# A change to a kernel

A Trainium2 kernel in Tile. Each change is traced through the code before it is run; then its result is given, and at the end why.

## The inputs

From the reference program:

~~~python
D_MODEL = 1024
BATCH = 1
SEQ = 512
DEPTH = 2
DEC_BATCH = 8
DEC_SEQ = 1
PAST_LEN = 2048
PAGE_SIZE = 128
N_A_LAYERS = DEPTH // 2
N_B_LAYERS = DEPTH - N_A_LAYERS
HEAD_DIM = 64
N_HEADS = D_MODEL // HEAD_DIM
N_KV_HEADS = 4
GROUP = N_HEADS // N_KV_HEADS
ROT_DIM = HEAD_DIM // 4
ROPE_THETA = 500000.0
WINDOW = 128
BLOCK = 128
CONV_WIDTH = 3
FFN_HIDDEN = -(-8 * D_MODEL // (3 * 256)) * 256
PLE_DIM = 256
RMS_EPS = 1e-6
NEG_INF = -1e30
kernel_name = "yoco_shortconv_swa_sink_decoder_step"
_drawn_inputs = setup_inputs
def setup_inputs(seed: int = 0) -> dict:
    key = jax.random.key(seed)
    ks = iter(jax.random.split(key, 40))
    f32 = jnp.float32
    def nrm(shape, scale):
        return jax.random.normal(next(ks), shape, f32) * scale
    w_buf = min(WINDOW, PAST_LEN)
    qw = N_HEADS * HEAD_DIM
    kvw = N_KV_HEADS * HEAD_DIM
    return {
        "x_prompt": nrm((BATCH, SEQ, D_MODEL), 1.0),
        "x_sample": nrm((DEC_BATCH, DEC_SEQ, D_MODEL), 1.0),
        "state_conv": nrm((N_A_LAYERS, DEC_BATCH, CONV_WIDTH - 1, D_MODEL), 1.0),
        "cache_k_win": nrm((DEC_BATCH, w_buf, N_KV_HEADS, HEAD_DIM), 1.0),
        "cache_v_win": nrm((DEC_BATCH, w_buf, N_KV_HEADS, HEAD_DIM), 1.0),
        "p_prompt": nrm((DEPTH, BATCH, SEQ, PLE_DIM), 1.0),
        "p_sample": nrm((DEPTH, DEC_BATCH, DEC_SEQ, PLE_DIM), 1.0),
        "norm_mix_g": 1.0 + nrm((DEPTH, D_MODEL), 0.02),
        "norm_ffn_g": 1.0 + nrm((DEPTH, D_MODEL), 0.02),
        "norm_ple_g": 1.0 + nrm((DEPTH, D_MODEL), 0.02),
        "kv_norm_g": 1.0 + nrm((D_MODEL,), 0.02),
        "final_norm_g": 1.0 + nrm((D_MODEL,), 0.02),
        "conv_w_in": nrm((N_A_LAYERS, D_MODEL, 3 * D_MODEL), D_MODEL ** -0.5),
        "conv_w": nrm((N_A_LAYERS, CONV_WIDTH, D_MODEL), CONV_WIDTH ** -0.5),
        "conv_w_out": nrm((N_A_LAYERS, D_MODEL, D_MODEL), D_MODEL ** -0.5),
        "w_k": nrm((D_MODEL, kvw), D_MODEL ** -0.5),
        "w_v": nrm((D_MODEL, kvw), D_MODEL ** -0.5),
        "w_q": nrm((N_B_LAYERS, D_MODEL, qw), D_MODEL ** -0.5),
        "sinks": nrm((N_B_LAYERS, N_HEADS), 0.5),
        "w_o": nrm((N_B_LAYERS, qw, D_MODEL), qw ** -0.5),
        "ffn_w_gate": nrm((DEPTH, D_MODEL, FFN_HIDDEN), D_MODEL ** -0.5),
        "ffn_w_up": nrm((DEPTH, D_MODEL, FFN_HIDDEN), D_MODEL ** -0.5),
        "ffn_w_down": nrm((DEPTH, FFN_HIDDEN, D_MODEL), FFN_HIDDEN ** -0.5),
        "ple_w_proj": nrm((DEPTH, PLE_DIM, D_MODEL), PLE_DIM ** -0.5),
        "ple_w_gate": nrm((DEPTH, D_MODEL, D_MODEL), D_MODEL ** -0.5),
    }
def setup_inputs(seed=0):
    import zlib
    import numpy as np
    out = dict(_drawn_inputs(seed))
    spreads = {}
    factors = {'norm_ffn_g': 3.933,
     'norm_ple_g': 64.0,
     'kv_norm_g': 8.374,
     'final_norm_g': 7.779,
     'sinks': 24.807}
    for name, (base, spread) in spreads.items():
        noise = np.random.default_rng([zlib.crc32(name.encode()), seed]).standard_normal(out[name].shape)
        drawn = base * np.exp(spread * noise) if base else spread * noise
        out[name] = __import__('jax').numpy.asarray(drawn.astype(out[name].dtype))
    for name, factor in factors.items():
        out[name] = (out[name] * factor).astype(out[name].dtype)
    return out
~~~

## The kernel

This version passes the check below. Parts that the changes do not touch are left out, as marked.

~~~python
from contextlib import ExitStack
import numpy as np
import concourse.bacc as bacc
import concourse.bass as bass
import concourse.tile as tile
from concourse import mybir
from concourse.bass_utils import run_bass_kernel_spmd
F32 = mybir.dt.float32
F32R = mybir.dt.float32r
I32 = mybir.dt.int32
BF16 = mybir.dt.bfloat16
AF = mybir.ActivationFunctionType
ALU = mybir.AluOpType
AX = mybir.AxisListType
D = 1024
S = 512
NB = 8
T = S + NB
TH = T // 2
KD = D // 128
FF = 2816
MF = FF // 128
NP = 4
ND = (MF - NP) // 2
PLE = 256
KP = PLE // 128
HD = 64
NH = 16
NKV = 4
GR = NH // NKV
WIN = 128
PAST = 2048
ROT = 16
THETA = 500000.0
EPS = 1e-6
NEG = -1e30
WARM = 9
MID = 7
AHEAD = 7
FILL = ((1, 3, 1, 9), (1, 0, 0, 0), (0, 2, 2, 1), (0, 1, 0, 1),
# ... lines 41 to 44 left out
SAMPLE_AT = (12, 42)
N_MIX0, N_FFN0, N_PLE0, N_KV, N_MIX1, N_FFN1, N_PLE1, N_FIN = range(8)
def _program(nc, a, o):
    with tile.TileContext(nc) as tc, ExitStack() as ctx:
        cp = ctx.enter_context(tc.tile_pool(name="const", bufs=1))
        ap = ctx.enter_context(tc.tile_pool(name="acts", bufs=1))
        tp = ctx.enter_context(tc.tile_pool(name="temps", bufs=6))
        sp = ctx.enter_context(tc.tile_pool(name="small", bufs=4))
        wr = ctx.enter_context(tc.tile_pool(name="wraw", bufs=3))
        wp = ctx.enter_context(tc.tile_pool(name="wpair", bufs=4))
        pp = ctx.enter_context(tc.tile_pool(name="ps2", bufs=1, space=bass.MemoryType.PSUM))
        pq = ctx.enter_context(tc.tile_pool(name="ps1", bufs=1, space=bass.MemoryType.PSUM))
        V, A, G, TE = nc.vector, nc.scalar, nc.gpsimd, nc.tensor
        def const(name, shape):
            t = cp.tile(shape, F32, tag=name, name=name)
            nc.sync.dma_start(t, a[name])
            return t
        def temp(name, dt=F32, shape=None):
            return tp.tile(shape or [128, T], dt, tag="t", name=name)
        banks = {"tags": "ABC", "i": 0}
        def ps2(name):
            tags = banks["tags"]
            banks["i"] += 1
            return pp.tile([128, 2, 512], F32, tag=tags[banks["i"] % len(tags)], name=name)
        def ps1(name, shape=None):
            return pq.tile(shape or [128, 512], F32, tag="b", bufs=1, name=name)
        def halves(t):
            return t.rearrange("p (a c) -> p a c", a=2)
        def slot(tag, shape, dt, name):
            return ap.tile(shape, dt, tag=tag, name=name)
        warm = sp.tile([128, 1], F32, tag="warm", bufs=1, name="warm")
        G.memset(warm, 0.0)
        A.copy(warm, warm)
        def preload(func, after):
            t = sp.tile([128, 1], F32, tag="pre", name=f"pre{func.name}")
            A.activation(t, after[:, :1], func, scale=0.0)
# ... lines 81 to 85 left out
        h = [cp.tile([128, T], F32, tag=f"h{k}", name=f"h{k}") for k in range(KD)]
        nc.sync.dma_start(h[0], a["xT"][:, 0, :])
        gains = cp.tile([128, 8, KD], F32, tag="gains", name="gains")
        A.dma_start(gains, a["gains"])
        ones = cp.tile([128, 128], F32, tag="ones", name="ones")
        G.memset(ones, 1.0 / D)
        unit = cp.tile([128, 1], F32, tag="unit", name="unit")
        G.memset(unit, 1.0)
        g8 = cp.tile([128, KD], F32, tag="g8", name="g8")
        V.tensor_scalar(g8, gains[:, N_MIX1, :], HD ** -0.5, None, ALU.mult)
        def gain(n, k):
            return g8[:, k:k + 1] if n == N_MIX1 else gains[:, n, k:k + 1]
        def xpair(i, name):
            t = slot(f"X{i}", [128, 2, T], F32R, name)
            return t[:, 0, :], t[:, 1, :]
        DTAGS = ["E2", "E3", "E4", "E5", "E0", "E1"] + [f"D{i}" for i in range(3, 11)]
        def dpairs(n, first, name):
            out, i = [], first
            while len(out) < n:
                tag = DTAGS[i]
                i += 1
                w = 1 if tag[0] == "E" else 2
                t = slot(tag, [128, w, 2, T], F32R, f"{name}{tag}")
                out += [(t[:, q, 0, :], t[:, q, 1, :]) for q in range(w)]
            return out[:n]
        def split_to(pair, src):
            A.copy(pair[0], src)
            V.tensor_tensor(pair[1], src, pair[0].bitcast(F32), ALU.subtract)
        def prep(pair, n, k):
            A.mul(pair[0], h[k], gain(n, k))
            V.scalar_tensor_tensor(pair[1], h[k], gain(n, k), pair[0].bitcast(F32), ALU.mult, ALU.subtract)
        def wsplit(w, name, step=8, dst=None):
            kt = w.shape[1]
            res = []
            for k0 in range(0, kt, step):
                n = min(step, kt - k0)
                raw = wr.tile([128, 8, 128], F32, tag="raw", name=f"{name}r{k0}")
                nc.sync.dma_start(raw[:, :n], w[:, k0:k0 + n, :])
                for q0 in range(0, n, 4):
                    q = min(4, n - q0)
                    if dst is None:
                        pr = wp.tile([128, 2, 4, 128], F32R, tag="pair", name=f"{name}p{k0 + q0}")
                    else:
                        pr = dst[:, :, k0 + q0:k0 + q0 + q]
                    A.copy(pr[:, 0, :q], raw[:, q0:q0 + q])
                    V.tensor_tensor(pr[:, 1, :q], raw[:, q0:q0 + q], pr[:, 0, :q].bitcast(F32), ALU.subtract)
                    res += [(pr[:, 0, i, :], pr[:, 1, i, :]) for i in range(q)]
            return res
        def dense_k(ps, ws, xs, k):
            (wh, wl), (xh, xl) = ws[k], xs[k]
            for i, (l, r) in enumerate(((wh, xh), (wh, xl), (wl, xh))):
                for c in range(2):
                    TE.matmul(ps[:, c, :TH], l, r[:, c * TH:(c + 1) * TH],
                              start=(k == 0 and i == 0), stop=(k == len(ws) - 1 and i == 2))
        def dense(w, xs, name, mid=None, ws=None):
            ps = ps2(name)
            ws = ws or wsplit(w, name)
            for k in range(len(ws)):
                if mid and k in mid:
                    mid[k]()
                dense_k(ps, ws, xs, k)
            return ps[:, :, :TH]
        def to_sbuf(ps, name):
            t = temp(name)
            A.copy(halves(t), ps)
            return halves(t)
        def products(ps, ws, xs, cols, mid=None):
            n = len(ws)
            for k in range(n):
                if mid and k in mid:
                    mid[k]()
                (wh, wl), (xh, xl) = ws[k], xs[k]
                for i, (l, r) in enumerate(((wh, xh), (wh, xl), (wl, xh))):
                    TE.matmul(ps, l, r[:, cols], start=(k == 0 and i == 0), stop=(k == n - 1 and i == 2))
        class Norm:
            def __init__(self, name, cols=slice(0, T)):
                self.name, self.cols, self.n, self.sq = name, cols, 0, None
                self.w = cols.stop - cols.start
                self.acc = cp.tile([128, T], F32, tag="acc" if cols.start or self.w == T else "r2", name=f"acc{name}")
            def add(self, k, last=False):
                x, acc = h[k][:, self.cols], self.acc[:, :self.w]
                if last:
                    self.sq = temp(f"sq{self.name}{k}")[:, :self.w]
                    A.activation(self.sq, x, AF.Square)
                elif self.n == 0:
                    A.activation(acc, x, AF.Square)
                else:
                    sq = temp(f"sq{self.name}{k}")[:, :self.w]
                    A.activation(sq, x, AF.Square)
                    V.tensor_tensor(acc, acc, sq, ALU.add)
                self.n += 1
            def newton(self, x, yi, y, e):
                with tc.high_priority():
                    self.newton_(x, yi, y, e)
            def newton_(self, x, yi, y, e):
                V.tensor_scalar(yi, x.bitcast(I32), 1, None, ALU.logical_shift_right)
                V.tensor_scalar(y.bitcast(I32), yi, -1.0, 1597463007.0, ALU.mult, ALU.add)
                for _ in range(3):
                    V.scalar_tensor_tensor(e, y, -0.5, y, ALU.mult, ALU.mult)
                    V.tensor_tensor(e, e, x, ALU.mult)
                    V.scalar_tensor_tensor(y, e, 1.5, y, ALU.add, ALU.mult)
            def finish(self):
                nm_ = self.name
                x, yi, e = temp(f"x{nm_}"), temp(f"yi{nm_}", I32), temp(f"e{nm_}")
                self.r = cp.tile([128, T], F32, tag="r", name=f"r{nm_}")
                for c, tag in enumerate("ob"):
                    cols = slice(c * TH, (c + 1) * TH)
                    ms = pq.tile([128, 512], F32, tag=tag, name=f"ms{nm_}{c}")[:, :TH]
                    TE.matmul(ms, ones, self.acc[:, cols], start=True, stop=True)
                    V.tensor_scalar(x[:, cols], ms, EPS, None, ALU.add)
                self.newton(x, yi, self.r, e)
            def start(self):
# ... lines 198 to 205 left out
                x, yi, y, e = (sp.tile([128, 8], d, tag=f"n{i}", bufs=1, name=f"n{i}{nm_}")[:q, :nq]
# ... lines 207 to 209 left out
                self.yr = yr = sp.tile([128, 2, 8], F32R, tag="nr", bufs=1, name=f"nr{nm_}")
# ... lines 211 to 213 left out
            def spread(self):
                nm_, w, yr, at, q = self.name, self.w, self.yr, self.at, self.q
                nq = len(at)
                if w == T:
                    self.r = cp.tile([128, T], F32, tag="r", name=f"r{nm_}")
                for lo, hi, tag in ((0, min(nq, 4), "o"), (4, nq, "b")):
                    if hi <= lo:
                        continue
                    ps = pq.tile([128, 512], F32, tag=tag, name=f"rb{nm_}{lo}")
# ... lines 223 to 229 left out
                    else:
                        self.r = ps[:, :w]
        def resid(m, ps, norm, nid, pair):
            V.tensor_tensor(halves(h[m]), halves(h[m]), ps, ALU.add)
            after(m, norm, nid, pair)
        def after(m, norm, nids, pairs):
            norm.add(m)
            for nid, pr in zip(nids, pairs):
                prep(pr[m], nid, m)
# ... lines 239 to 243 left out
        def first_half(q, k0):
            raw, pr = first[q]
            nc.sync.dma_start(raw[:, k0:k0 + 4], a["w_in"][q, :, k0:k0 + 4, :])
            A.copy(pr[:, 0, k0:k0 + 4], raw[:, k0:k0 + 4])
            V.tensor_tensor(pr[:, 1, k0:k0 + 4], raw[:, k0:k0 + 4], pr[:, 0, k0:k0 + 4].bitcast(F32), ALU.subtract)
# ... lines 249 to 264 left out
        identr = cp.tile([128, 128], F32R, tag="identr", name="identr")
# ... lines 266 to 271 left out
        nsink = cp.tile([128, NH], F32, tag="nsink", name="nsink")
        V.tensor_scalar(nsink, sinkb, -1.0, None, ALU.mult)
        cs = cp.tile([128, KD, 2 + 2 * NB], F32, tag="cs", name="cs")
# ... lines 275 to 286 left out
        for j in range(KD):
            pc = pc1 if j == 1 else dense(a["w_in"][3 * j], cx, f"pc{j}") if j else None
            px_ = dense(a["w_in"][3 * j + 1], cx, f"px{j}") if j else None
            if j == 0:
                r = nm.r
                r2 = cp.tile([128, T], F32, tag="r2", name="r2")
# ... lines 293 to 315 left out
        def operands(i, nf):
            n = f"{i}"
            x1 = slot("D3", [128, 4, T], F32, f"xn1{n}")
            x2 = slot("DP", [128, 4, T], F32, f"xn2{n}")
            for k in range(KD):
                V.scalar_tensor_tensor((x1, x2)[k // 4][:, k % 4], h[k], gain((N_FFN0, N_FFN1)[i], k), nf.r,
                                       ALU.mult, ALU.mult)
                if k % 4 == 3:
                    yield
            b11, b12, b21, b22 = x1[:, :, :TH], x1[:, :, TH:], x2[:, :, :TH], x2[:, :, TH:]
            t1, t2, t3, t4 = (slot(f"E{q}", [128, 4, TH], F32, f"t{q}{n}") for q in range(2, 6))
            res = {}
            def split(p, src, tag, dma=False):
                t = slot(tag, [128, 2, 4, TH], F32R, f"xs{p}{n}")
                A.copy(t[:, 0], src)
                low(t[:, 1], src, t[:, 0], dma)
                res[p] = t
            split(1, b11, "D4")
            V.tensor_tensor(t1, b12, b11, ALU.subtract)
            V.scalar_tensor_tensor(t2, t1, -1.0, b22, ALU.mult, ALU.subtract)
            yield
            split(6, t2, "D5")
            split(5, t1, "D6")
            yield
            V.tensor_tensor(t3, b12, b22, ALU.add)
            V.tensor_tensor(t4, t2, b21, ALU.add)
            yield
            split(2, b21, "D8", True)
            split(3, b22, "D9", True)
            yield
            split(7, t3, "D7")
            split(4, t4, "D10", True)
            yield res
        def low(dst, src, hi, dma=False):
            if dma:
                A.mul(dst, src, -1.0)
                G.dma_start(out=dst, in_=src, accum_op=ALU.add)
            else:
                V.tensor_tensor(dst, src, hi.bitcast(F32), ALU.subtract)
        rings = {"raw": (("raw",) * 3 + ("E0", "E1", "E2"), []), "pair": (("pair",) * 4 + ("E3",), [])}
        def ring(kind, shape, dt, name):
            tags, used = rings[kind]
            tag = tags[len(used) % len(tags)]
            used.append(tag)
            if tag != kind:
                return slot(tag, shape, dt, name)
            return (wr if kind == "raw" else wp).tile(shape, dt, tag=kind, name=name)
        ORDER = (1, 6, 5, 7, 2, 3, 4)
        def weights(i, res):
            def split(d, p, src, tag=None):
                hi = ring("pair", [128, 2, 4, 128], F32R, f"wh{p}{i}{d}")
                A.copy(hi, src)
                if tag is None:
                    lo = ring("pair", [128, 2, 4, 128], F32R, f"wl{p}{i}{d}")
                    low(lo, src, hi)
                else:
                    lo = los[tag]
                res[d, p] = hi, lo
            for d in range(ND):
                n = f"{i}{d}"
                raw, los = {}, {}
                for q in (0, 2, 3, 1):
                    raw[q] = ring("raw", [128, 2, 4, 128], F32, f"w{q}r{n}")
                    nc.sync.dma_start(raw[q], a["w_gu"][i, d, q])
                a11, a12, a21, a22 = (raw[q] for q in range(4))
                split(d, 1, a11)
                for src, tag in ((a12, "E4"), (a22, "E5")):
                    los[tag] = slot(tag, [128, 2, 4, 128], F32R, f"wl{tag}{n}")
                    low(los[tag], src, None, True)
                yield
                s13 = slot("D3", [128, 2, 2, 4, 128], F32, f"s13{n}")
                s24 = slot("DP", [128, 2, 2, 4, 128], F32, f"s24{n}")
                s1, s3, s2, s4 = s13[:, 0], s13[:, 1], s24[:, 0], s24[:, 1]
                V.tensor_tensor(s1, a21, a22, ALU.subtract)
                V.tensor_tensor(s2, s1, a11, ALU.subtract)
                split(d, 6, s2)
                yield
                split(d, 5, s1)
                yield
                V.tensor_tensor(s3, a21, a11, ALU.subtract)
                split(d, 7, s3)
                yield
                split(d, 2, a12, "E4")
                yield
                V.tensor_tensor(s4, a12, s2, ALU.add)
                split(d, 3, s4)
                yield
                split(d, 4, a22, "E5")
                yield
        def product(ps, w, x, start):
            for e in range(2):
                for k in range(4):
                    for q, (l, r) in enumerate(((0, 0), (0, 1), (1, 0))):
                        TE.matmul(ps[:, e, :TH], w[l][:, e, k, :], x[:, r, k, :],
                                  start=(start and k == 0 and q == 0), stop=(k == 3 and q == 2),
                                  skip_group_check=not start)
        def gate_up(i, d, xs, w, ahead, out):
            n = f"{i}{d}"
            def mul(ps, c, t, half):
                A.activation(c[:, 0], ps[:, 0], AF.Silu)
                V.tensor_tensor(out[t][:, half * TH:(half + 1) * TH], c[:, 0], ps[:, 1], ALU.mult)
            def add(dst, ps, src):
                V.tensor_tensor(dst, ps, src, ALU.add)
            def prod(ps, p, start):
                next(ahead, None)
                product(ps, w[d, p], xs[p], start)
            pa, pb, pd = (ps2(f"p{c}{n}") for c in "abd")
            qa, qb, qd = (p[:, :, :TH] for p in (pa, pb, pd))
            s1, u2, u3 = (halves(temp(f"{c}{n}")) for c in ("s1", "u2", "u3"))
            prod(pa, 1, True)
            A.copy(s1, qa)
            prod(pb, 6, True)
            add(u2, qb, s1)
            prod(pd, 5, True)
            prod(pb, 7, False)
            add(u3, qb, s1)
            add(u3, qd, u3)
            prod(pa, 2, False)
            mul(u3, u3, 1, 1)
            mul(qa, halves(temp(f"c11{n}")), 0, 0)
            prod(pd, 3, False)
            add(u2, qd, u2)
            mul(u2, u2, 0, 1)
            prod(pb, 4, False)
            add(s1, qb, s1)
            mul(s1, s1, 1, 0)
        def ffn(i, fx, nf):
            hid, w = [], {}
            ops = operands(i, nf)
            ahead = weights(i, w)
            plain = [(a[f"w_{n}"][i, m], f"{n[0]}{i}{m}") for m in range(NP) for n in ("gate", "up")]
            mid = [{MID: nf.start}, {4: nf.spread}]
            ws, ps, xs = wsplit(*plain[0]), [], None
            for j in range(2 * NP):
                wn = wsplit(*plain[j + 1]) if j + 1 < 2 * NP else None
                if wn is None:
                    for _ in range(2):
                        next(ahead)
                ps.append(dense(None, fx, plain[j][1], mid[j] if j < 2 else None, ws))
                ws = wn
                if j % 2:
                    m = j // 2
                    t, u = temp(f"tg{i}{m}"), temp(f"tu{i}{m}")
                    V.tensor_tensor(halves(t), ps[j - 1], halves(nf.r), ALU.mult)
                    A.activation(t, t, AF.Silu)
                    V.tensor_tensor(halves(u), ps[j], halves(nf.r), ALU.mult)
                    hid.append(cp.tile([128, T], F32, tag=("tabc", "tabs", "k32", "r2")[m], name=f"hid{i}{m}"))
                    V.tensor_tensor(hid[m], t, u, ALU.mult)
                for _ in range((0, 2, 1, 1, 2, 1, 0, 0)[j]):
                    xs = next(ops)
            for d in range(ND):
                if d < KD:
                    t = slot(f"X{d}", [128, 2, T], F32, f"hid{i}d{d}")
                    out = [t[:, 0], t[:, 1]]
                else:
                    out = [cp.tile([128, T], F32, tag=tag, name=f"hid{i}{tag}") for tag in ("acc", "r")]
                gate_up(i, d, xs, w, ahead, out)
                hid += out
            hid2, ws = [], []
            for j, tag in enumerate(("D3", "E0", "E1", "E2", "D4", "D5", "D6", "D7", "D8", "D9", "D10", "E3", "E4", "E5")):
                if j % 5 == 0:
                    ws += wsplit(a["w_down"][i, 0, :, j // 5 * 8:min(j // 5 * 8 + 8, MF)], f"d{i}0{j}")
                nw = 1 if tag[0] == "E" else 2
                t = slot(tag, [128, nw, 2, T], F32R, f"hid{i}{tag}")
                for q in range(nw):
                    hid2.append((t[:, q, 0, :], t[:, q, 1, :]))
                    split_to(hid2[-1], hid[len(hid2) - 1])
            hid = hid2
            dp = slot("DP", [128, KP, 2, T], F32R, f"p{i}")
            pe = [(dp[:, q, 0, :], dp[:, q, 1, :]) for q in range(KP)]
            px = [xpair(k, f"px{i}{k}") for k in range(KD)]
            nq = Norm(f"q{i}")
            for m in range(KD):
                if m == 2:
                    preload(AF.Sigmoid, h[0])
                    for q in range(KP):
                        pt = temp(f"pt{i}{q}")
                        nc.sync.dma_start(pt, a["pT"][i, :, q, :])
                        split_to(pe[q], pt)
                pd = dense(a["w_down"][i, m], hid, f"d{i}{m}", ws=ws if m == 0 else None)
                resid(m, pd, nq, ((N_PLE0, N_PLE1)[i],), (px,))
            return px, pe, nq
        fx = [xpair(k, f"fx0{k}") for k in range(KD)]
        nf = Norm("f0")
        for m in range(KD):
            if m == 2:
                preload(AF.Silu, h[0])
            po = dense(a["w_out"][m], yx, f"po{m}")
            resid(m, po, nf, (N_FFN0,), (fx,))
        px, pe, nq = ffn(0, fx, nf)
        kx, mx = dpairs(KD, 0, "kx"), dpairs(KD, 7, "mx")
        nk = Norm("k")
        pg = {}
        for i in range(KD + 1):
# ... lines 510 to 523 left out
        tabc = const("tabc", [128, T])
        tabs = const("tabs", [128, T])
        dp = slot("DP", [128, 2, T], F32, "rope")
        cr, sr = dp[:, 0, :], dp[:, 1, :]
        shuf = list(range(8, 16)) + list(range(0, 8)) + list(range(16, 32))
        ksm = cp.tile([128, 2, NB], F32, tag="ksm", name="ksm")
        vsm = cp.tile([128, 2, NB], F32, tag="vsm", name="vsm")
        qsm = cp.tile([128, 8, NB], F32, tag="qsm", name="qsm")
        def rope(ps, name, t=None, E=G):
            q = temp(f"{name}a")
            V.stream_shuffle(halves(q), ps, shuf)
            E.tensor_tensor(q, q, sr, ALU.mult)
            t = temp(f"{name}b") if t is None else t
            V.tensor_tensor(halves(t), ps, halves(cr), ALU.mult)
            E.tensor_tensor(t, t, q, ALU.add)
            return t
        def rows(e):
            return slice(e * HD, (e + 1) * HD)
        def ksplit(p, tiles, t):
            for e in range(2):
                hi, lo = tiles[e]
                for d in (e, 1 - e):
                    A.copy(hi[rows(d)], t[rows(e)])
                for d in (e, 1 - e):
                    V.tensor_tensor(lo[rows(d)], t[rows(e)], hi[rows(e)].bitcast(F32), ALU.subtract)
            return tiles
# ... lines 550 to 554 left out
        for p, pk in enumerate(pks):
# ... lines 556 to 558 left out
            t = rope(pk, f"k{p}", cp.tile([128, T], F32, tag="k32", name="k32") if p else None)
# ... lines 560 to 566 left out
        for p in range(2):
            pv = dense(a["w_v"][p], kx, f"v{p}")
            t = cp.tile([128, T], F32, tag="r2", name="vt1") if p else temp("vt0")
# ... lines 570 to 573 left out
        def vsplit(p, tag):
            vv = slot(tag, [128, 2, 4, 3, HD], F32R, f"vv{p}")
            G.memset(vv[:, :, :, 1, :].bitcast(F32), 0.0)
            ps = ps2(f"vps{p}")[:, 0].rearrange("p (n e d) -> p n e d", n=4, e=2)
            for n in range(4):
                TE.transpose(ps[:, n].rearrange("p e d -> p (e d)"), vt[p][:, n * 128:(n + 1) * 128], ident)
            A.copy(vv[:, 0, :, 0::2, :], ps)
            V.tensor_tensor(vv[:, 1, :, 0::2, :], ps, vv[:, 0, :, 0::2, :].bitcast(F32), ALU.subtract)
            return vv.rearrange("p x n e d -> p x n (e d)")
# ... lines 583 to 586 left out
        def qrope(t_, ps):
            t = rope(ps, f"q{t_}", E=V if t_ in (2, 3) else G)
            G.tensor_copy(qsm[:, t_, :], t[:, S:])
            return t
        def qsplit(t_, t):
            qx[t_] = q2 = slot(f"X{t_}", [128, 2, T], F32R, f"q{t_}")
            for e in range(2):
                A.copy(q2[rows(e), e], t[rows(e)])
            for e in range(2):
                V.tensor_tensor(q2[rows(1 - e), e], t[rows(e)], q2[rows(e), e].bitcast(F32), ALU.subtract)
        class Attn:
            def __init__(self, p, kt, vv, oh, ol):
                self.p, self.kt, self.vv, self.oh, self.ol = p, kt, vv, oh, ol
                self.P, self.PT, self.sums, self.po = {}, {}, {}, None
            def score(self, u):
# ... lines 602 to 606 left out
                ps = pp.tile([128, 4, 256], F32, tag="C", name=f"s{nm_}")
# ... lines 608 to 611 left out
                P = self.P[u] = slot(f"E{e}", [128, 4, 256], F32, f"P{nm_}")
                mxs = sp.tile([128, 4], F32, tag="mxs", name=f"mxs{nm_}")
# ... lines 614 to 617 left out
                nmx = sp.tile([128, 4], F32, tag="nmx", name=f"nmx{nm_}")
                V.scalar_tensor_tensor(nmx, mxs, -1.0, nsink[:, 8 * p + 4 * e:8 * p + 4 * e + 4], ALU.mult, ALU.min)
                es = sp.tile([128, 4], F32, tag="es", name=f"es{nm_}")
                V.tensor_tensor(es, sk, nmx, ALU.add)
                self.sums[u] = sp.tile([128, 4], F32, tag="sm", name=f"sm{nm_}"), es, nmx, w
            def exps(self, u):
                P, (sm, es, nmx, w) = self.P[u], self.sums[u]
                for j in range(4):
                    A.activation(P[:, j, :w], P[:, j, :w], AF.Exp, bias=nmx[:, j:j + 1], accum_out=sm[:, j:j + 1])
                A.activation(es, es, AF.Exp)
            def norm(self, u):
                P, (sm, es, _, w) = self.P[u], self.sums.pop(u)
                V.tensor_tensor(sm, sm, es, ALU.add)
                V.reciprocal(sm, sm)
                for j in range(4):
                    if j < 2:
                        A.mul(P[:, j, :w], P[:, j, :w], sm[:, j:j + 1])
                    else:
                        G.tensor_scalar(P[:, j, :w], P[:, j, :w], sm[:, j:j + 1], 1.0, ALU.mult, ALU.mult)
            def turn(self, u, c):
                nm_ = f"{self.p}{u}{c}"
                if c == 0:
                    self.PT[u] = [slot(f"E{2 + 2 * (u % 2) + i}", [128, 2, 512], F32R, f"PT{nm_}{i}") for i in range(2)]
                hi, lo = (t[:, c] for t in self.PT[u])
                pt = ps1(f"pt{nm_}")
                for j in range(4):
                    TE.transpose(pt[:, j * 128:(j + 1) * 128], self.P[u][:, j, c * 128:(c + 1) * 128], ident)
                A.copy(hi, pt)
                V.tensor_tensor(lo, pt, hi.bitcast(F32), ALU.subtract)
            def value(self, u):
                n, e = divmod(u, 2)
                nk_ = 1 if n == 0 else 2
                if e == 0:
                    self.po = pq.tile([128, 512], F32, tag="o", bufs=1, name=f"av{self.p}{n}")
# ... lines 652 to 662 left out
        def otiles(p, th, tl):
            return slot(th, [128, 4, T], F32R, f"oh{p}"), slot(tl, [128, 4, T], F32R, f"ol{p}")
        def sample(p, ks_tag, vc_tag, oh, ol):
# ... lines 666 to 672 left out
            sq, own, st, sov = (sp.tile([128, NB, 8], F32, tag=f"s{n}", bufs=1, name=f"s{n}{p}")
# ... lines 674 to 682 left out
            def flat(t):
                return t.rearrange("p b c -> p (b c)")
            def blocks(t):
                return t.rearrange("p (b c) -> p b c", b=NB)
# ... lines 687 to 692 left out
            mxs, nmx, es, sm = (sp.tile([64, 1], F32, tag=f"s{n}", bufs=1, name=f"s{n}{p}")
# ... lines 694 to 699 left out
            P = temp(f"sP{p}")[:64, :WIN + 1]
# ... lines 701 to 719 left out
        def steps(tiles):
            def load(i):
                w, _, name = tiles[i][:3]
                raw = wr.tile([128, 8, 128], F32, tag="raw", name=f"{name}r")
                nc.sync.dma_start(raw[:, :w.shape[1]], w)
                return raw[:, :w.shape[1]]
            def cast(raw, k, name):
                pr = wp.tile([128, 2, 4, 128], F32R, tag="pair", name=f"{name}p{k}")
                A.copy(pr[:, 0], raw[:, k:k + 4])
                V.tensor_tensor(pr[:, 1], raw[:, k:k + 4], pr[:, 0].bitcast(F32), ALU.subtract)
                return [(pr[:, 0, i, :], pr[:, 1, i, :]) for i in range(4)]
# ... lines 731 to 734 left out
            for i, (_, xs, name, done) in enumerate(tiles):
# ... lines 736 to 738 left out
                for k in range(len(cur)):
# ... lines 740 to 744 left out
                    yield
        def wo_tile(p, m, oh, ol, done):
            return a["w_o"][m, :, 4 * p:4 * p + 4], [(oh[:, j], ol[:, j]) for j in range(4)], f"o{p}{m}", done
        for t_ in range(4):
            if t_ == 2:
                kk1 = ksplit(1, [[cp.tile([128, T], F32R, tag=g, name=f"kk1{g}") for g in gs]
# ... lines 751 to 753 left out
        o0 = otiles(0, "D3", "D10")
        pending = []
        def later(n, fn, *args):
            pending.append([n, fn, args])
        def q_done(t_):
            return lambda ps: later(0, lambda: later(6, qsplit, t_, qrope(t_, ps)))
        def add_h(m):
            return lambda ps: later(1, V.tensor_tensor, halves(h[m]), halves(h[m]), ps, ALU.add)
# ... lines 762 to 765 left out
        def run_pending(every=False):
            for job in pending:
                job[0] -= 1
            while pending and (every or pending[0][0] <= 0):
                _, fn, args = pending.pop(0)
                fn(*args)
        def pump(n):
            nonlocal left
            for _ in range(min(n, left)):
                run_pending()
                next(gen, None)
            left -= min(n, left)
# ... lines 778 to 780 left out
        def tick(u, i):
            nonlocal event
            pump(FILL[u + 1][i])
            p = samples[1] is not None
            if event >= SAMPLE_AT[p]:
                next(samples[p], None)
            event += 1
        def each(what, u, *args):
            if 0 <= u < 16:
                getattr(att[u // 8], what)(u % 8, *args)
# ... lines 791 to 808 left out
                o1 = att[1].oh, att[1].ol = otiles(1, "D8", "D9")
# ... lines 810 to 829 left out
        px, pe, nq = ffn(1, fx, nf)
        wj, wg = [], []
        def load_last(m):
            if m % 2 == 0:
                t = slot(DTAGS[m // 2], [128, 2, 2, KP, 128], F32R, f"wj{m}")
                for q in range(2):
                    wsplit(a["w_proj"][1, m + q], f"wj{m + q}", dst=t[:, q])
                    wj.append([(t[:, q, 0, k], t[:, q, 1, k]) for k in range(KP)])
            if m < 2:
                wg.append(wsplit(a["w_pgate"][1, m], f"wg{m}"))
            else:
                t = slot(f"D{1 + m}", [128, 2, KD, 128], F32R, f"wg{m}")
                wg.append([(t[:, 0, k], t[:, 1, k]) for k in range(KD)])
                wsplit(a["w_pgate"][1, m], f"wg{m}", dst=t)
        def out_y(ny):
            for k in range(0, KD, 2):
                t = temp(f"y{k}{ny.name}", shape=[128, 2, TH])
                for q in range(2):
                    V.scalar_tensor_tensor(t[:, q], h[k + q][:, ny.cols], gain(N_FIN, k + q), ny.r, ALU.mult, ALU.mult)
                nc.sync.dma_start(o["y"][:, k:k + 2, ny.cols], t)
        def last(c, mid):
            cols = slice(c * TH, (c + 1) * TH)
            ny = Norm(f"y{c}", cols)
            gate, lag = {}, 2 - c
# ... lines 854 to 882 left out
_OUTS = {
# ... lines 884 to 889 left out
}
def _wtiles(w):
    kin, kout = w.shape[-2:]
    w = w.reshape(w.shape[:-2] + (kin // 128, 128, kout // 128, 128))
    n = w.ndim - 4
    return w.transpose(tuple(range(n)) + (n + 2, n + 1, n, n + 3))
def _fmajor(x):
    t, f = x.shape
    return x.reshape(t, f // 128, 128).transpose(2, 1, 0)
def _tables():
    half = ROT // 2
# ... lines 901 to 913 left out
def _layout(i):
    i = {k: np.asarray(v) for k, v in i.items()}
    r = {}
    r["xT"] = _fmajor(np.concatenate([i["x_prompt"][0], i["x_sample"][:, 0]], 0))
    r["pT"] = np.stack([_fmajor(np.concatenate([i["p_prompt"][l, 0], i["p_sample"][l, :, 0]], 0)) for l in range(2)])
    w_in = i["conv_w_in"][0].reshape(D, 3, KD, 128)[:, [1, 2, 0]]
    r["w_in"] = _wtiles(w_in.transpose(0, 2, 1, 3).reshape(D, 3 * D))
    r["w_out"] = _wtiles(i["conv_w_out"][0])
    g, u = _wtiles(i["ffn_w_gate"]), _wtiles(i["ffn_w_up"])
    r["w_gate"], r["w_up"] = g[:, :NP], u[:, :NP]
    gu = np.stack([g[:, NP:], u[:, NP:]], 3).reshape(2, ND, 2, 128, 2, 2, 4, 128)
    r["w_gu"] = gu.transpose(0, 1, 2, 5, 3, 4, 6, 7).reshape(2, ND, 4, 128, 2, 4, 128)
    r["w_down"] = _wtiles(i["ffn_w_down"])
    r["w_pgate"] = _wtiles(i["ple_w_gate"])
    r["w_proj"] = _wtiles(i["ple_w_proj"])
    r["w_k"] = _wtiles(i["w_k"])
    r["w_v"] = _wtiles(i["w_v"])
    wq = i["w_q"][0].reshape(D, 2, 2, GR, HD).transpose(0, 1, 3, 2, 4).reshape(D, D)
    r["w_q"] = _wtiles(wq)
    wo = i["w_o"][0].reshape(2, 2, GR, HD, D).transpose(0, 2, 1, 3, 4).reshape(D, D)
    r["w_o"] = _wtiles(wo)
    g = np.stack([i["norm_mix_g"][0], i["norm_ffn_g"][0], i["norm_ple_g"][0], i["kv_norm_g"],
                  i["norm_mix_g"][1], i["norm_ffn_g"][1], i["norm_ple_g"][1], i["final_norm_g"]])
# ... lines 937 to 942 left out
    r["sinkr"] = np.tile(i["sinks"][0].reshape(2, 8).T, (NB, 1))
# ... lines 944 to 946 left out
def kernel(**inputs):
    arrays = _layout(inputs)
    nc = bacc.Bacc("TRN2", target_bir_lowering=False, num_devices=1)
    a = {k: nc.dram_tensor(f"in_{k}", v.shape, mybir.dt.from_np(v.dtype), kind="ExternalInput").ap()
         for k, v in arrays.items()}
    o = {k: nc.dram_tensor(f"out_{k}", s, F32, kind="ExternalOutput").ap() for k, s in _OUTS.items()}
    _program(nc, a, o)
    res = run_bass_kernel_spmd(nc, [{f"in_{k}": v for k, v in arrays.items()}], core_ids=[0]).results[0]
    res = {k: np.asarray(res[f"out_{k}"]) for k in _OUTS}
# ... lines 956 to 966 left out
~~~

## The check

Each version is built for the chip and then run in the instruction-level simulator with its race detector on. The run must end, and the outputs must be finite and agree with the reference within bounds. A version can fail by a data race, a semaphore race, a deadlock, NaN or inf, wrong values, a read of memory that it has not written, or a refusal by the build. The simulator fills memory that was never written with NaN and refuses most reads of bytes that still belong to an earlier tile. Tile gives a tile its slot at its first write; tiles of one tag take their slots in the order in which the code first writes them, while other ready work may be reordered; a deadlock over slots is found when the kernel is built.

## Change 1, to the kernel above

~~~diff
--- before.py
+++ after.py
@@ -22,6 +22,7 @@
 MF = FF // 128
 NP = 4
 ND = (MF - NP) // 2
+FP = MF - 8
 PLE = 256
 KP = PLE // 128
 HD = 64
@@ -329,7 +330,7 @@
                 t = slot(tag, [128, 2, 4, TH], F32R, f"xs{p}{n}")
                 A.copy(t[:, 0], src)
                 low(t[:, 1], src, t[:, 0], dma)
-                res[p] = t
+                res[p] = t[:, 0], t[:, 1]
             split(1, b11, "D4")
             V.tensor_tensor(t1, b12, b11, ALU.subtract)
             V.scalar_tensor_tensor(t2, t1, -1.0, b22, ALU.mult, ALU.subtract)
@@ -361,30 +362,34 @@
                 return slot(tag, shape, dt, name)
             return (wr if kind == "raw" else wp).tile(shape, dt, tag=kind, name=name)
         ORDER = (1, 6, 5, 7, 2, 3, 4)
-        def weights(i, res):
-            def split(d, p, src, tag=None):
-                hi = ring("pair", [128, 2, 4, 128], F32R, f"wh{p}{i}{d}")
+        def weights(w, key, res, stags, ltags):
+            def split(d, p, src, q=None):
+                hi = ring("pair", [128, 2, 4, 128], F32R, f"wh{p}{key}{d}")
                 A.copy(hi, src)
-                if tag is None:
-                    lo = ring("pair", [128, 2, 4, 128], F32R, f"wl{p}{i}{d}")
+                if q not in ltags:
+                    lo = ring("pair", [128, 2, 4, 128], F32R, f"wl{p}{key}{d}")
                     low(lo, src, hi)
                 else:
-                    lo = los[tag]
+                    lo = los[q]
                 res[d, p] = hi, lo
-            for d in range(ND):
-                n = f"{i}{d}"
+            for d in range(w.shape[0]):
+                n = f"{key}{d}"
                 raw, los = {}, {}
                 for q in (0, 2, 3, 1):
                     raw[q] = ring("raw", [128, 2, 4, 128], F32, f"w{q}r{n}")
-                    nc.sync.dma_start(raw[q], a["w_gu"][i, d, q])
+                    nc.sync.dma_start(raw[q], w[d, q])
                 a11, a12, a21, a22 = (raw[q] for q in range(4))
-                split(d, 1, a11)
-                for src, tag in ((a12, "E4"), (a22, "E5")):
-                    los[tag] = slot(tag, [128, 2, 4, 128], F32R, f"wl{tag}{n}")
-                    low(los[tag], src, None, True)
+                def added(q):
+                    los[q] = slot(ltags[q], [128, 2, 4, 128], F32R, f"wl{ltags[q]}{n}")
+                    low(los[q], raw[q], None, True)
+                if 0 in ltags:
+                    added(0)
+                split(d, 1, a11, 0)
+                added(1)
+                added(3)
                 yield
-                s13 = slot("D3", [128, 2, 2, 4, 128], F32, f"s13{n}")
-                s24 = slot("DP", [128, 2, 2, 4, 128], F32, f"s24{n}")
+                s13 = slot(stags[0], [128, 2, 2, 4, 128], F32, f"s13{n}")
+                s24 = slot(stags[1], [128, 2, 2, 4, 128], F32, f"s24{n}")
                 s1, s3, s2, s4 = s13[:, 0], s13[:, 1], s24[:, 0], s24[:, 1]
                 V.tensor_tensor(s1, a21, a22, ALU.subtract)
                 V.tensor_tensor(s2, s1, a11, ALU.subtract)
@@ -395,33 +400,29 @@
                 V.tensor_tensor(s3, a21, a11, ALU.subtract)
                 split(d, 7, s3)
                 yield
-                split(d, 2, a12, "E4")
+                split(d, 2, a12, 1)
                 yield
                 V.tensor_tensor(s4, a12, s2, ALU.add)
                 split(d, 3, s4)
                 yield
-                split(d, 4, a22, "E5")
+                split(d, 4, a22, 3)
                 yield
         def product(ps, w, x, start):
             for e in range(2):
                 for k in range(4):
                     for q, (l, r) in enumerate(((0, 0), (0, 1), (1, 0))):
-                        TE.matmul(ps[:, e, :TH], w[l][:, e, k, :], x[:, r, k, :],
+                        TE.matmul(ps[:, e, :TH], w[l][:, e, k, :], x[r][:, k, :],
                                   start=(start and k == 0 and q == 0), stop=(k == 3 and q == 2),
                                   skip_group_check=not start)
-        def gate_up(i, d, xs, w, ahead, out):
-            n = f"{i}{d}"
-            def mul(ps, c, t, half):
-                A.activation(c[:, 0], ps[:, 0], AF.Silu)
-                V.tensor_tensor(out[t][:, half * TH:(half + 1) * TH], c[:, 0], ps[:, 1], ALU.mult)
+        def seven(n, d, xs, w, ahead, done):
             def add(dst, ps, src):
                 V.tensor_tensor(dst, ps, src, ALU.add)
             def prod(ps, p, start):
                 next(ahead, None)
                 product(ps, w[d, p], xs[p], start)
-            pa, pb, pd = (ps2(f"p{c}{n}") for c in "abd")
+            pa, pb, pd = (ps2(f"p{c}{n}{d}") for c in "abd")
             qa, qb, qd = (p[:, :, :TH] for p in (pa, pb, pd))
-            s1, u2, u3 = (halves(temp(f"{c}{n}")) for c in ("s1", "u2", "u3"))
+            s1, u2, u3 = (halves(temp(f"{c}{n}{d}")) for c in ("s1", "u2", "u3"))
             prod(pa, 1, True)
             A.copy(s1, qa)
             prod(pb, 6, True)
@@ -431,18 +432,47 @@
             add(u3, qb, s1)
             add(u3, qd, u3)
             prod(pa, 2, False)
-            mul(u3, u3, 1, 1)
-            mul(qa, halves(temp(f"c11{n}")), 0, 0)
+            done(u3, 1, 1)
+            done(qa, 0, 0)
             prod(pd, 3, False)
             add(u2, qd, u2)
-            mul(u2, u2, 0, 1)
+            done(u2, 0, 1)
             prod(pb, 4, False)
             add(s1, qb, s1)
-            mul(s1, s1, 1, 0)
+            done(s1, 1, 0)
+        def gate_up(i, d, xs, w, ahead, out):
+            def done(x, t, half):
+                c = halves(temp(f"c11{i}{d}")) if (t, half) == (0, 0) else x
+                A.activation(c[:, 0], x[:, 0], AF.Silu)
+                V.tensor_tensor(out[t][:, half * TH:(half + 1) * TH], c[:, 0], x[:, 1], ALU.mult)
+            seven(f"{i}", d, xs, w, ahead, done)
+        def inner_operands(i, x1, x2):
+            n = f"{i}"
+            res = {}
+            for p, tag in ((1, "D7"), (6, "D8"), (5, "D9"), (7, "D10"), (2, "DP")):
+                t = slot(tag, [128, 2, 4, TH], F32R, f"ys{p}{n}")
+                res[p] = t[:, 0], t[:, 1]
+            for p, tags in ((3, ("X0", "X1")), (4, ("X2", "X3"))):
+                res[p] = [slot(tag, [128, 4, TH], F32R, f"ys{p}{n}{tag}") for tag in tags]
+            for q in range(2):
+                b11, b12 = x1[q][:, :, :TH], x1[q][:, :, TH:]
+                b21, b22 = x2[q][:, :, :TH], x2[q][:, :, TH:]
+                t1 = cp.tile([128, 2, TH], F32, tag=("tabc", "tabs")[q], name=f"y1{n}{q}")
+                t2 = cp.tile([128, 2, TH], F32, tag=("k32", "r2")[q], name=f"y2{n}{q}")
+                t3, t4 = (halves(temp(f"y{c}{n}{q}")) for c in "34")
+                V.tensor_tensor(t1, b12, b11, ALU.subtract)
+                V.scalar_tensor_tensor(t2, t1, -1.0, b22, ALU.mult, ALU.subtract)
+                V.tensor_tensor(t3, b12, b22, ALU.add)
+                V.tensor_tensor(t4, t2, b21, ALU.add)
+                for p, src in ((1, b11), (6, t2), (5, t1), (7, t3), (2, b21), (3, b22), (4, t4)):
+                    hi, lo = (c[:, 2 * q:2 * q + 2] for c in res[p])
+                    A.copy(hi, src)
+                    low(lo, src, hi)
+                yield res
         def ffn(i, fx, nf):
             hid, w = [], {}
             ops = operands(i, nf)
-            ahead = weights(i, w)
+            ahead = weights(a["w_gu"][i], f"{i}", w, ("D3", "DP"), {1: "E4", 3: "E5"})
             plain = [(a[f"w_{n}"][i, m], f"{n[0]}{i}{m}") for m in range(NP) for n in ("gate", "up")]
             mid = [{MID: nf.start}, {4: nf.spread}]
             ws, ps, xs = wsplit(*plain[0]), [], None
@@ -463,38 +493,62 @@
                     V.tensor_tensor(hid[m], t, u, ALU.mult)
                 for _ in range((0, 2, 1, 1, 2, 1, 0, 0)[j]):
                     xs = next(ops)
+            couples = []
             for d in range(ND):
-                if d < KD:
-                    t = slot(f"X{d}", [128, 2, T], F32, f"hid{i}d{d}")
+                if d:
+                    t = slot(f"X{d - 1}", [128, 2, T], F32, f"hid{i}d{d}")
+                    couples.append(t)
                     out = [t[:, 0], t[:, 1]]
                 else:
                     out = [cp.tile([128, T], F32, tag=tag, name=f"hid{i}{tag}") for tag in ("acc", "r")]
                 gate_up(i, d, xs, w, ahead, out)
                 hid += out
             hid2, ws = [], []
-            for j, tag in enumerate(("D3", "E0", "E1", "E2", "D4", "D5", "D6", "D7", "D8", "D9", "D10", "E3", "E4", "E5")):
-                if j % 5 == 0:
-                    ws += wsplit(a["w_down"][i, 0, :, j // 5 * 8:min(j // 5 * 8 + 8, MF)], f"d{i}0{j}")
+            for j, tag in enumerate(("D3", "E0", "E1", "E2", "D4", "D5", "D6", "E3", "E4", "E5")):
+                if j in (0, 4):
+                    ws += wsplit(a["w_down"][i, 0, :, 2 * j:min(2 * j + 8, FP)], f"d{i}0{j}")
                 nw = 1 if tag[0] == "E" else 2
                 t = slot(tag, [128, nw, 2, T], F32R, f"hid{i}{tag}")
                 for q in range(nw):
                     hid2.append((t[:, q, 0, :], t[:, q, 1, :]))
                     split_to(hid2[-1], hid[len(hid2) - 1])
-            hid = hid2
-            dp = slot("DP", [128, KP, 2, T], F32R, f"p{i}")
-            pe = [(dp[:, q, 0, :], dp[:, q, 1, :]) for q in range(KP)]
-            px = [xpair(k, f"px{i}{k}") for k in range(KD)]
-            nq = Norm(f"q{i}")
+            ops = inner_operands(i, couples[4:6], couples[6:8])
+            w = {}
+            ahead = weights(a["w_dd"][i], f"d{i}", w, ("D3", "D4"), {0: "X4", 1: "E4", 3: "E5"})
             for m in range(KD):
                 if m == 2:
                     preload(AF.Sigmoid, h[0])
-                    for q in range(KP):
-                        pt = temp(f"pt{i}{q}")
-                        nc.sync.dma_start(pt, a["pT"][i, :, q, :])
-                        split_to(pe[q], pt)
-                pd = dense(a["w_down"][i, m], hid, f"d{i}{m}", ws=ws if m == 0 else None)
-                resid(m, pd, nq, ((N_PLE0, N_PLE1)[i],), (px,))
-            return px, pe, nq
+                if m == KD - 1:
+                    next(ahead)
+                    next(ahead)
+                pd = dense(a["w_down"][i, m], hid2, f"d{i}{m}", ws=ws if m == 0 else None)
+                V.tensor_tensor(halves(h[m]), halves(h[m]), pd, ALU.add)
+                if m in (2, 4):
+                    xs = next(ops)
+            nq = Norm(f"q{i}")
+            nid, pairs = (N_PLE0, N_PLE1)[i], []
+            for dd in range(2):
+                if dd == 0:
+                    for tag in ("D5", "D6"):
+                        t = slot(tag, [128, 2, 2, T], F32R, f"px{i}{tag}")
+                        pairs += [(t[:, q, 0, :], t[:, q, 1, :]) for q in range(2)]
+                else:
+                    pairs += [xpair(k, f"px{i}{k}") for k in range(4, KD)]
+                def done(x, t, half):
+                    for e in range(2):
+                        m = 4 * dd + 2 * e + t
+                        c = h[m][:, half * TH:(half + 1) * TH]
+                        V.tensor_tensor(c, c, x[:, e], ALU.add)
+                        if (t, half) in ((0, 1), (1, 0)):
+                            after(m, nq, (nid,), (pairs,))
+                seven(f"d{i}", dd, xs, w, ahead, done)
+            dp = slot("DP", [128, KP, 2, T], F32R, f"p{i}")
+            pe = [(dp[:, q, 0, :], dp[:, q, 1, :]) for q in range(KP)]
+            for q in range(KP):
+                pt = temp(f"pt{i}{q}")
+                nc.sync.dma_start(pt, a["pT"][i, :, q, :])
+                split_to(pe[q], pt)
+            return pairs, pe, nq
         fx = [xpair(k, f"fx0{k}") for k in range(KD)]
         nf = Norm("f0")
         for m in range(KD):
@@ -838,7 +892,7 @@
             if m < 2:
                 wg.append(wsplit(a["w_pgate"][1, m], f"wg{m}"))
             else:
-                t = slot(f"D{1 + m}", [128, 2, KD, 128], F32R, f"wg{m}")
+                t = slot(("D3", "D4", "D7", "D8", "D9", "D10")[m - 2], [128, 2, KD, 128], F32R, f"wg{m}")
                 wg.append([(t[:, 0, k], t[:, 1, k]) for k in range(KD)])
                 wsplit(a["w_pgate"][1, m], f"wg{m}", dst=t)
         def out_y(ny):
@@ -923,7 +977,10 @@
     r["w_gate"], r["w_up"] = g[:, :NP], u[:, :NP]
     gu = np.stack([g[:, NP:], u[:, NP:]], 3).reshape(2, ND, 2, 128, 2, 2, 4, 128)
     r["w_gu"] = gu.transpose(0, 1, 2, 5, 3, 4, 6, 7).reshape(2, ND, 4, 128, 2, 4, 128)
-    r["w_down"] = _wtiles(i["ffn_w_down"])
+    d = _wtiles(i["ffn_w_down"])
+    r["w_down"] = d[:, :, :, :FP]
+    d = d[:, :, :, FP:].reshape(2, 2, 2, 2, 128, 2, 4, 128)
+    r["w_dd"] = d.transpose(0, 1, 3, 5, 4, 2, 6, 7).reshape(2, 2, 4, 128, 2, 4, 128)
     r["w_pgate"] = _wtiles(i["ple_w_gate"])
     r["w_proj"] = _wtiles(i["ple_w_proj"])
     r["w_k"] = _wtiles(i["w_k"])
~~~

### Trace

1. The diff, hunk by hunk.
   - `FP = MF - 8` gives 14.
   - `operands.split` stores a pair of views instead of a tile.
   - `weights` takes its source, key, `stags` and `ltags`. It can also build the low part of product 1 in a slot of its own.
   - `product` indexes `x[r][:, k, :]`.
   - `seven` is factored out of `gate_up` and takes a `done` callback.
   - `inner_operands` is new. It writes tags D7 to D10, DP, X0 to X3, tabc, tabs, k32, r2 and temps.
   - `ffn`: hidden couples move to X0..X7 for d = 1..8, and acc/r serve d = 0. `hid2` has ten tags. The down projection keeps 14 k-tiles dense and does 8 by two `seven` calls with `w_dd`. `px` moves to D5, D6 and X4..X7, and `dp` comes later.
   - `load_last` changes its tags, and `_layout` slices `w_down` and adds `w_dd`.

2. Counts of hidden tiles. `hid` has 4 plain tiles, 2 from d = 0 and 16 from d = 1..8, so 22. The widths of `hid2` are D3 2, E0..E2 3, D4..D6 6, E3..E5 3, so 14 = FP. The source tiles are the 4 plain ones, acc, r and X0..X3. `couples[4:8]` are X4..X7, that is hid 14..21. `wsplit` is called at j = 0 for 0:8 and at j = 4 for 8:14, which makes 14 weight pairs. These agree.

3. Slot sizes. `[128, 4, TH]` is 4160 bytes and an X tag already holds `[128, 2, T]`, 4160 bytes. The X4 low part is 4096. s24 in D4 is 8192 against 8320. The `y1` tiles are 2080, equal to `[128, T]`. `wg` at 8192 fits D3, D4 and D7..D10. No tag grows, so space is no concern.

4. Outer `weights`, after refactoring. `ltags` is {1: "E4", 3: "E5"}. `split(d, 1, a11, 0)` finds 0 absent and takes the ring, as before. `added(1)` and `added(3)` do what the loop over (a12, a22) did. The ring order is unchanged. Each d uses 4 raw entries and 12 pair entries (7 high parts, 5 low parts). `gate_up` with (t, half) = (0, 0) still uses a fresh temp for `qa`; the other three work in place. Equivalent.

5. `inner_operands`. Are its sources still alive? `x1[q]` and `x2[q]` are X4..X7. X0..X3 are overwritten only after `split_to` has read hid 6..13 in program order. D7..D10 held the outer operands, whose last reads precede. tabc, tabs, k32, r2 held the plain hid 0..3, also consumed by `split_to`. The two `next(ops)` come at m = 2 and m = 4, so both halves are written before `seven`. The X4 reads (q = 0) come before the later X4 low part. Nothing lost here.

6. Algebra and layout. `done` gets x[:, e] for output tile 4·dd + 2·e + t. In `_layout`, output index m splits as (dd, e, t). The reshape is (layer, dd, e, t, p, kblock, k, col) and the transpose (0, 1, 3, 5, 4, 2, 6, 7) gives layer, dd, (t, kblock), p, e, k, col. The quadrant q = 2t + kblock matches `w_gu`, whose split is (t, p, kblock, e, k, col) with transpose (…, 2, 5, 3, 4, 6, 7). If e·2 + t is the m order, `m = 4 * dd + 2 * e + t` agrees. The source kblock 0 is hid 14..17 and kblock 1 is 18..21, as `couples[4:6]` and `couples[6:8]` give.

7. Now the inner weight generator against the dense loop. At m = 7 the code runs `next(ahead)` twice, and only then `dense(a["w_down"][i, 7], hid2, …, ws=None)`, which calls `wsplit` inside. Which slots do the two chunks take? The raw ring has tags `("raw",)*3 + E0, E1, E2`. In ffn(0) the outer generator is exhausted: 2 + 9·7 = 65 calls against 63 chunks, using 36 raw entries, and 36 mod 6 = 0. So for inner d = 0, a11 (q = 0), a21 (q = 2) and a22 (q = 3) land on tag "raw" and a12 (q = 1) on E0.

8. Tag "raw" in `wr` has 3 bufs, and `wsplit` draws from the same pool and tag. After earlier `wsplit` raws (m ≤ 6) drain, the first writes are a11, a21, a22 in that order, then the two raws of `wsplit` for m = 7 (k 0..7, k 8..13). Those need one of a11, a21, a22 to be released.

9. When are those released? Their readers include
   - a21 and a22: `V.tensor_tensor(s1, a21, a22, ALU.subtract)`;
   - a11: `V.tensor_tensor(s2, s1, a11, ALU.subtract)`.

   Here `s13 = slot(stags[0], …)` with `stags[0]` = "D3", and `s1 = s13[:, 0]`. `acts` has bufs = 1, so s1 needs D3 free.

10. Who holds D3? `hid2[0]` and `hid2[1]`, written at j = 0 of the `hid2` loop. `dense` for every m, m = 7 included, reads them at k = 0 and 1 as `xs[k]`. So D3 is released only after the m = 7 matmuls with k = 0 and 1. These need `ws[0]`, which `wsplit` makes from its first raw tile.

11. Can reordering break the loop? The chain is: m = 7 raw needs a "raw" slot; all three are held until s1 or s2 has run; s1 needs D3; D3 needs the m = 7 dense; that dense needs the m = 7 raw. The raws of m = 7 cannot be first written ahead of a11, a21, a22, since one tag keeps code order. E0, held by `hid2[2]`, blocks a12 likewise but adds nothing to free a slot. In the outer use the case differs: at j = 7 the two `next(ahead)` come when `ws` for the last plain product was already split, so no later `wsplit` of a plain product stood behind the ring. The cycle is closed on every schedule.

12. Remaining places. Inside `seven`, next number 8 (d = 1, chunk 1) comes at the sixth product; its E5 write waits for product 4 of d = 0, whose weights were all made by then, so that is no cycle. X4's low part for d = 1 waits only for product 1. `dp` is written after both `seven` calls. The matmul, activation and accumulate-DMA forms are those already used, the DMA accumulate being issued from GpSimd, as the Trainium skill's DMA page requires.

13. Weighing. Layout, counts, sizes and operand forms hold. The certain fault is the slot cycle between tag "raw" and D3 at m = 7 of the first `ffn`, found while the kernel is scheduled in the build, before any value is computed. The forecast is a deadlock.

Verdict before the run: it deadlocks (chance of passing: 4 in 100).

### Result

The version deadlocked.

~~~text
DeadlockException: Deadlock detected!
Tile ssq1_8633 (needed by I-8637, InstMemset from kernel.py::729) is waiting for a slot of tag 'ssq' of pool 'small' (bufs=1); all of that tag's slots are held by ssq0_7989.
Tile w1rd00_5693 (needed by I-5694, InstDMACopy from kernel.py::380) is waiting for a slot of tag 'E0' of pool 'acts' (bufs=1); all of that tag's slots are held by hid0E0_4893.
Tile w2rd01_5973 (needed by I-5974, InstDMACopy from kernel.py::380) is waiting for a slot of tag 'E2' of pool 'acts' (bufs=1); all of that tag's slots are held by hid0E2_4899.
Tile w0rd01_5971 (needed by I-5972, InstDMACopy from kernel.py::380) is waiting for a slot of tag 'E1' of pool 'acts' (bufs=1); all of that tag's slots are held by hid0E1_4896.
Tile vv0_7346 (needed by I-7347, InstMemset from kernel.py::630) is waiting for a slot of tag 'D9' of pool 'acts' (bufs=1); all of that tag's slots are held by ys50_5228.
Tile s13d00_5706 (needed by I-5854, InstTensorTensor from kernel.py::400) is waiting for a slot of tag 'D3' of pool 'acts' (bufs=1); all of that tag's slots are held by hid0D3_4888.
Tile d07r0_5715 (needed by I-5716, InstDMACopy from kernel.py::124) is waiting for a slot of tag 'raw' of pool 'wraw' (bufs=3); all of that tag's slots are held by w0rd00_5687, w2rd00_5689, w3rd00_5691.
Tile wlE5d00_5703 (needed by I-5704, InstActivation from kernel.py::352) is waiting for a slot of tag 'E5' of pool 'acts' (bufs=1); all of that tag's slots are held by hid0E5_4931.
If the tiles on a line above must be live at the same time, raise bufs= for their tag or give some of them another tag.
  line 1010, in kernel: _program(nc, a, o)
  line 49, in _program: with tile.TileContext(nc) as tc, ExitStack() as ctx:
~~~

## Trying a fix

Steps 7 to 11 found this fault. The message ties d07r0_5715 on 'raw' to w0rd00_5687, w2rd00_5689 and w3rd00_5691, and s13d00_5706 on 'D3' to hid0D3_4888. The raws of m = 7 must precede those of `ahead` in tag order.

~~~diff
--- before.py
+++ after.py
@@ -519,8 +519,8 @@
                 if m == 2:
                     preload(AF.Sigmoid, h[0])
+                pd = dense(a["w_down"][i, m], hid2, f"d{i}{m}", ws=ws if m == 0 else None)
                 if m == KD - 1:
                     next(ahead)
                     next(ahead)
-                pd = dense(a["w_down"][i, m], hid2, f"d{i}{m}", ws=ws if m == 0 else None)
                 V.tensor_tensor(halves(h[m]), halves(h[m]), pd, ALU.add)
                 if m in (2, 4):
~~~

The m = 7 raws now come before the three ring raws, and every reader of D3, E0, E4 and E5 among the `hid2` tiles precedes the new first writes, so the cycle opens. No tile or byte is added. The ring reaches ffn(1) at other positions (44 mod 6 = 2, 130 mod 5 = 0), which seems harmless. What remains is a hidden fault in left-out lines, where `px` in D5 and D6 meets `mx`, or the error bounds. Chance of passing: 77 in 100.

The patched version passed the check.

The run confirms that the moved `next(ahead)` calls cure the fault for the check, though the patched version was not run on a chip. Code order gives up the two prefetch steps ahead of the m = 7 product. The try's "must precede" is too strong, since other tags for the prefetched tiles could also open the cycle. Splitting the weights of m = 7 before `next(ahead)` would be another way to the same tag order. The forecast's doubt about `mx` guessed at left-out lines.

## Why change 1 failed

The check's text gives the rule: tiles of one tag are first written in code order. A slot comes free only after its holder's last use. A load inside a later call therefore cannot overtake a prefetch on the same tag. Where prefetched tiles fill every slot of the tag, the reads that would free one must not wait for a slot which the later call has to release. Here `a11`, `a21` and `a22` fill "raw", and each has a reader that needs `s1` in D3, which the m = 7 product still holds.

Before the change the ring loads that stood ahead of a down projection's own loads had no reader that waited for that projection: the outer steps are used up by then. At j = 7 the last plain weights were already split.

On a chip. The build stops while the instructions are being ordered, so no program exists and nothing reaches a chip.

The trace in hindsight. The forecast of a deadlock was right, and steps 7 to 11 decided it: the ring position, the three "raw" slots, D3 under `hid2[0]` and `hid2[1]`, and the late `wsplit`.

Step 6 is false in "(t, p, kblock, e, k, col)". The reshape of the stacked gate and up weights gives t, p, e, kblock, k, col, and only then does the transpose yield the quadrant 2t + kblock that the step concludes. Its conclusion stands.

The recounts of 22 hidden tiles, 14 of them in `hid2`, of 63 chunks against 65 calls, of 36 raw entries, and of 8192 against 8320 bytes hold. The pass of the patched version settles the layout and liveness doubts of steps 5, 6 and 12 for this check. No step named a second fault, and the run showed none.

To carry over. When a prefetch generator is advanced before a call that loads its own weights from the same tag, count whether the prefetch takes every slot, and check whether any reader of the prefetched tiles needs a slot that only that later call can release.
